# A change to a kernel

A Trainium2 kernel in Tile. Each change is traced through the code before it is run; then its result is given, and at the end why.

## The inputs

From the reference program:

~~~python
D_MODEL = 1024
BATCH = 1
SEQ = 256
DEPTH = 2
N_A_LAYERS = (DEPTH + 1) // 2
N_B_LAYERS = DEPTH - N_A_LAYERS
GDN_HEADS = 8
GDN_HEAD_DIM = 128
GDN_WIDTH = GDN_HEADS * GDN_HEAD_DIM
GDN_CONV = 4
GDN_CHUNK = 64
NSA_HEADS = 16
NSA_GROUPS = 4
NSA_HPG = NSA_HEADS // NSA_GROUPS
NSA_HEAD_DIM = 64
NSA_WIDTH = NSA_HEADS * NSA_HEAD_DIM
CMP_BLOCK = 32
CMP_STRIDE = 16
CMP_HIDDEN = 2 * NSA_HEAD_DIM
SEL_BLOCK = 64
TOP_N = 16
WINDOW = 512
Q_BLOCK = 128
N_BRANCHES = 3
N_KV_PARTS = 2 * N_BRANCHES
REL_BUCKETS = 32
REL_MAX_DIST = 128
MOE_GROUPS = 4
MOE_EXPERTS_PER_GROUP = 4
MOE_EXPERTS = MOE_GROUPS * MOE_EXPERTS_PER_GROUP
MOE_TOP_K = 2
MOE_HIDDEN = 256
DEEPNORM_ALPHA = (2 * DEPTH) ** 0.25
DEEPNORM_BETA = (8 * DEPTH) ** -0.25
LN_EPS = 1e-5
NORM_EPS = 1e-6
NEG_INF = -1e30
HEAD_DIM = 64
A_Q_HEADS = 8
A_KV_HEADS = 2
WINDOW_2 = 128
B_HEADS = 8
WIN_ROWS = 8
WIN_COLS = 16
QCOLS = 16
KCOLS = QCOLS + WIN_COLS
C_Q_HEADS = 8
C_KV_HEADS = 2
A_Q = A_Q_HEADS * HEAD_DIM
def setup_inputs(seed=0):
    out = dict(first_inputs(seed))
    for name, value in second_inputs(seed + 1).items():
        if name != "x":
            out[name + "_2"] = value
    return out
def setup_inputs(seed=0):
    import zlib
    import numpy as np
    out = dict(_drawn_inputs(seed))
    spreads = {}
    factors = {'gdn_norm_w': 8.0,
     'cmp_k_pos': 8.0,
     'cmp_v_pos': 3.503,
     'ln_mix_g': 2.679,
     'ln_ffn_g': 3.301,
     'moe_b_grp': 5.711,
     'moe_b_rt': 8.0,
     'ffn1_norm_2': 4.687,
     'mix_norm_2': 8.0,
     'sink_a_2': 8.0,
     'rpb_b_2': 4.922,
     'qnorm_c_2': 8.0,
     'knorm_c_2': 8.0,
     'ffn2_norm_2': 4.97,
     'final_norm_2': 2.734}
    for name, (base, spread) in spreads.items():
        noise = np.random.default_rng([zlib.crc32(name.encode()), seed]).standard_normal(out[name].shape)
        drawn = base * np.exp(spread * noise) if base else spread * noise
        out[name] = jnp.asarray(drawn.astype(out[name].dtype))
    for name, factor in factors.items():
        out[name] = (out[name] * factor).astype(out[name].dtype)
    return out
~~~

## The kernel

This version passes the check below. Parts that the changes do not touch are left out, as marked.

~~~python
import math
from contextlib import ExitStack
import numpy as np
import concourse.bass as bass
import concourse.tile as tile
from concourse import mybir
F32 = mybir.dt.float32
F32R = mybir.dt.float32r
I32 = mybir.dt.int32
AF = mybir.ActivationFunctionType
OP = mybir.AluOpType
AX = mybir.AxisListType
PSUM = bass.MemoryType.PSUM
D = 1024
KB = 8
T = 256
ALPHA = 4.0 ** 0.25
NEG = -1e30
# ... lines 19 to 24 stand in the diff
_o = 48
for _e in range(1, 17):
    if _e < 16:
        MOE_GU[_e] = _o
        _o += 32
    if _e > 1:
        MOE_DN[_e - 1] = _o
        _o += 16
VEC = {}
for _i, _n in enumerate(["lmg0", "lmb0", "lfg0", "lfb0", "lmg1", "lmb1", "lfg1", "lfb1",
                         "f1n0", "mxn0", "f2n0", "f1n1", "mxn1", "f2n1", "fin"]):
    VEC[_n] = 8 * _i
NVEC = 120
class K:
    def __init__(s, nc, tc, I, ctx):
        s.nc, s.tc, s.I = nc, tc, I
        pool = lambda name, bufs, **k: ctx.enter_context(tc.tile_pool(name=name, bufs=bufs, **k))
        s.cp = pool("const", 1)
        s.ring = pool("ring", 4)
        s.hp = pool("hres", 1)
        s.xp = pool("xsplit", 1)
        s.sp = pool("small", 2)
        s.dp = pool("dram", 1, space=bass.MemoryType.DRAM)
        s.ps = pool("ps", 5, space=PSUM)
        s.pg = pool("pg", 3, space=PSUM)
        s.W = I["W"]
        s.chunk = 0
        s.groups = []
        s.cur = None
        s.split_by = lambda g: "AV"
        s.ngroup = 0
        s.ahead = 2
        s.clock = 0
        s.queue = []
        s.pump = None
        s.ones = s.cp.tile([128, 128], F32, name="ones")
        nc.gpsimd.memset(s.ones, 1.0)
        s.mhalf = s.cp.tile([128, 3], F32, name="mhalf")
        nc.gpsimd.memset(s.mhalf, -0.5)
    def consts(s):
        s.ident = s.const("ident", [128, 128])
        s.vecs = s.const("vecs", [128, NVEC])
    def const(s, name, shape, pool=None, eng=None):
        t = (pool or s.cp).tile(shape, F32, name="c_" + name)
        (eng or s.nc.scalar).dma_start(t, s.I[name])
        return t
    def table(s, name):
        s.tc.keep_in_program_order(s.nc.scalar.preload_act_table_set(name))
    def bank(s, big=False):
        return (s.pg if big else s.ps).tile([128, 512], F32, name="bankg" if big else "bank")
    def later(s, n, fn):
        s.queue.append((s.clock + n, fn))
    def tick(s):
        s.clock += 1
        due = [q for q in s.queue if q[0] <= s.clock]
        s.queue = [q for q in s.queue if q[0] > s.clock]
        for _, fn in due:
            fn()
        if s.pump is not None:
            s.pump()
    def flush(s):
        while s.queue:
            s.clock += 1
            due = [q for q in s.queue if q[0] <= s.clock]
            s.queue = [q for q in s.queue if q[0] > s.clock]
            for _, fn in due:
                fn()
    @staticmethod
    def pipeline(units, lags):
        for n in range(len(units) + lags[-1]):
            for i, lag in enumerate(lags):
                if 0 <= n - lag < len(units):
                    units[n - lag][i]()
            yield
    def fill(s):
        nc = s.nc
        while len(s.groups) < s.ahead and s.chunk < 2 * s.W.shape[0]:
            c, half = divmod(s.chunk, 2)
            r = s.ring.tile([128, 1024], F32, name="wraw", bufs=RAW)
            nc.sync.dma_start(r, s.W[c][:, half * 1024:(half + 1) * 1024])
            s.chunk += 1
            wh = s.ring.tile([128, 1024], F32R, name="wh")
            wl = s.ring.tile([128, 1024], F32R, name="wl")
            by = s.split_by(s.ngroup)
            s.ngroup += 1
            if by[0] == "A":
                nc.scalar.activation(wh, r, AF.Copy)
            else:
                (nc.gpsimd if by[0] == "P" else nc.vector).tensor_copy(wh, r)
            (nc.gpsimd if by[1] == "P" else nc.vector).tensor_sub(wl, r, wh.bitcast(F32))
            s.groups.append((wh, wl))
    def nb(s, n=1):
        if s.cur is None or s.cur[1] == 8:
            s.fill()
            s.cur = [s.groups.pop(0), 0]
            s.fill()
        (wh, wl), b = s.cur
        assert b + n <= 8
        s.cur[1] = b + n
        sl = slice(b * 128, (b + n) * 128)
        return wh[:, sl], wl[:, sl]
    def mm3(s, out, w, x, start, stop, **k):
        (wh, wl), (xh, xl) = w, x
        mm = s.nc.tensor.matmul
        mm(out, wh, xh, start=start, stop=False, **k)
        mm(out, wh, xl, start=False, stop=False, **k)
        mm(out, wl, xh, start=False, stop=stop, **k)
    def tile1(s, kbs, x, N, tick=True, mid=False):
        ps = s.bank(True)
        for kb in range(kbs):
            s.mm3(ps[:, :N], s.nb(), x(kb), kb == 0, kb == kbs - 1)
# ... lines 136 to 143 left out
    def rsqrt(s, x, n, mul, eps, out=None):
        v = s.nc.vector
        P = x.shape[0]
# ... lines 147 to 154 left out
        y = out if out is not None else s.sp.tile([128, n], F32, name="rs_y%d" % n)[:P]
# ... lines 156 to 158 left out
        for _ in range(3):
# ... lines 160 to 165 left out
    def split(s, x, h, l, eng=None):
        s.nc.scalar.activation(h, x, AF.Copy)
        s.nc.vector.tensor_sub(l, x, h.bitcast(F32))
    def vec(s, name, kb):
        return s.vecs[:, VEC[name] + kb:VEC[name] + kb + 1]
    def residual_norm(s, tiles_, h, g, b, alpha=ALPHA, meta=None):
        nc = s.nc
        V, A, G, PE = nc.vector, nc.scalar, nc.gpsimd, nc.tensor
        r = h[:, :, :T]
        two = lambda x: x.unsqueeze(1).to_broadcast([128, 2, T])
        pb, pv = s.bank(), s.bank()
        cm = s.np.tile([128, T], F32, name="ln_c", bufs=1)
        a1 = s.np.tile([128, 2, T], F32, name="ln_a1", bufs=1)
        a2 = s.np.tile([128, 2, T], F32, name="ln_a2", bufs=1)
# ... lines 180 to 182 left out
        def sums(x, i, last=False):
            for t in range(2):
                PE.matmul(pv[:, 2 * i + t:2 * i + t + 1], x[:, t * 128:(t + 1) * 128], s.ones[:, 0:1],
                          start=n[0] == 0, stop=last, skip_group_check=True)
                n[0] += 1
# ... lines 188 to 191 left out
        def halfway():
            A.activation(cm, pb[:, :T], AF.Copy, scale=2.0 / D)
# ... lines 194 to 201 left out
            V.tensor_add(a1, r[:, 0:2], r[:, 2:4])
            G.tensor_add(a2, q0, q1)
        for m, ps in tiles_:
            w = ps.shape[1] // T
            rm = r[:, m:m + w]
            ps = ps.rearrange("p (a b) -> p a b", a=w)
            if m < 4:
                V.scalar_tensor_tensor(rm, rm, alpha, ps, op0=OP.mult, op1=OP.add)
                for k in range(m, m + w):
                    s.later(1, lambda k=k: total(k))
                if m + w == 4:
                    s.flush()
                    halfway()
                continue
            V.tensor_add(rm, rm, ps)
            if m + w == 6:
                q = squares(4, 2)
                V.tensor_add(a1, a1, r[:, 4:6])
                V.tensor_add(a1[:, 0], a1[:, 0], a1[:, 1])
                G.tensor_add(a2, a2, q)
                V.tensor_add(a2[:, 0], a2[:, 0], a2[:, 1])
                s.later(1, lambda: sums(a1[:, 0], 0))
                s.later(1, lambda: sums(a2[:, 0], 1))
            elif m >= 6:
                q = squares(m, w)
                f1, f2 = r[:, m], q[:, 0]
                if w == 2:
                    f1 = a1[:, 1]
                    V.tensor_add(f1, r[:, 6], r[:, 7])
                    V.tensor_add(f2, f2, q[:, 1])
                s.later(1, lambda f1=f1: sums(f1, 0, m + w == 8))
                s.later(1, lambda f2=f2: sums(f2, 1, m + w == 8))
        s.flush()
        st = s.np.tile([128, 4, 2], F32, name="ln_st", bufs=1)
        mu, nv, va, mr = (st[:, i] for i in range(4))
        V.tensor_scalar(mu, pv[:, 0:2], 1.0 / D, None, op0=OP.mult)
        V.scalar_tensor_tensor(nv, mu, -1.0, mu, op0=OP.mult, op1=OP.mult)
        V.tensor_scalar(nv, nv, 1e-5, None, op0=OP.add)
        V.scalar_tensor_tensor(va, pv[:, 2:4], 1.0 / D, nv, op0=OP.mult, op1=OP.add)
        rs = s.np.tile([128, 2], F32, name="ln_rs", bufs=1)
        G.tensor_tensor(rs, va, s.mhalf[:, :2], op=OP.pow)
        V.tensor_mul(mr, mu, rs)
        pr = s.bank()
        for t in range(2):
            s.rows(pr[:, t * 128:(t + 1) * 128], rs[:, t:t + 1])
            s.rows(pr[:, T + t * 128:T + (t + 1) * 128], mr[:, t:t + 1])
        if meta is None:
            xh = s.xp.tile([128, KB, 272], F32R, name="xh", tag="xh")
            xl = s.xp.tile([128, KB, 272], F32R, name="xl", tag="xl")
        for k in range(0, KB, 2):
            y = s.np.tile([128, 2, T], F32, name="ln_y", tag="ln_sq")
            for sl in ([slice(0, 1), slice(1, 2)] if k == 0 else [slice(0, 2)]):
# ... lines 254 to 257 left out
                for j in range(sl.start, sl.stop):
                    kb = k + j
                    gv, bv = s.vec(g, kb), s.vec(b, kb)
                    if meta is None:
# ... lines 262 to 267 left out
        return h if meta is not None else (h, xh, xl)
    def gdn(s):
        nc, I, tc = s.nc, s.I, s.tc
        V, A, G, PE = nc.vector, nc.scalar, nc.gpsimd, nc.tensor
        f4 = lambda t: t.rearrange("p a b -> p (a b)")
        with ExitStack() as ctx:
            one = ctx.enter_context(tc.tile_pool(name="gdn", bufs=1))
            two = ctx.enter_context(tc.tile_pool(name="gdn2", bufs=2))
# ... lines 276 to 279 left out
            for k in range(0, KB, 2):
                A.dma_start(h[:, k:k + 2, :T], I["xT"][:, k:k + 2])
            s.fill()
            wab = s.const("w_ab", [128, KB, 16], one)
            rowsb = one.tile([128, 16], F32, name="gdn_rows")
            A.dma_start(rowsb, I["gdn_rows"].to_broadcast([128, 16]))
# ... lines 286 to 292 left out
            for k in range(0, KB, 2):
                s.split(h[:, k:k + 2, :T], xh[:, k:k + 2, :T], xl[:, k:k + 2, :T])
            X = lambda kb: (xh[:, kb, :T], xl[:, kb, :T])
            tile_ = lambda: s.tile1(KB, X, T, mid=True)
            at = lambda n, fn: s.later(n - s.clock, fn)
# ... lines 298 to 340 left out
            def decay_rows(hh):
                pg = s.bank()
                for j in range(2):
                    for t in range(2):
                        c = t * 8 + hh + j
                        o = (j * 2 + t) * 128
                        s.rows(pg[:, o:o + 128], gc[:, c:c + 1])
                        V.scalar_tensor_tensor(E[:, hh + j, t], pg[:, o:o + 128], ngc[:, c:c + 1], gneg,
                                               op0=OP.add, op1=OP.add)
                ev = E[:, hh:hh + 2].rearrange("p a b c -> p (a b c)")
                A.activation(ev, ev, AF.Exp)
                if hh == 6:
# ... lines 353 to 361 left out
            def conv_taps(m, ps, c=None):
                c = two.tile([128, T], F32, name="g_conv", bufs=3) if c is None else c
# ... lines 364 to 369 left out
            def sumsq(x, dst, hd, when):
                sq = two.tile([128, T], F32, name="g_sq", bufs=3)
# ... lines 372 to 376 left out
                s.later(when, go)
# ... lines 378 to 389 left out
            def key_a(hd):
# ... lines 391 to 393 left out
                kbs[hd] = two.tile([128, T], F32, name="g_kb", bufs=3)
                V.tensor_mul(kbs[hd], fm[:, hd], pb[:, :T])
            def key_b(hd):
                kb_ = kbs[hd]
                pk = s.bank()
                for t in range(2):
                    sl = slice(t * 128, (t + 1) * 128)
                    PE.matmul(pk[:, sl], fm[:, hd, sl], kb_[:, sl], start=True, stop=True)
                    PE.transpose(pk[:, 256 + t * 128:384 + t * 128], fm[:, hd, sl], s.ident)
                for t in range(2):
                    c = t * 8 + hd
                    sl = slice(t * 128, (t + 1) * 128)
# ... lines 406 to 410 left out
            W = one.tile([128, 16, 16], F32, name="W")
# ... lines 412 to 417 left out
            def invert():
                packed = lambda n: scr[n].rearrange("m d j i -> d m (j i)")
                spread = lambda n: scr[n].rearrange("m d j i -> (d j) m i")
                for d_ in range(8):
                    sl = slice(d_ * 16, d_ * 16 + 16)
                    A.dma_start(scr[0, :, d_].rearrange("m j i -> j m i"), kk16[sl, :, sl])
                A.dma_start(W.rearrange("p j i -> p (j i)"), packed(0))
                with tc.high_priority(offset=400):
                    for j in range(15):
                        n = 15 - j
                        wv = W[:, j, j + 1:16].unsqueeze(2).to_broadcast([128, n, j + 1])
# ... lines 429 to 432 left out
                    V.tensor_copy(W, Ti.rearrange("p a b -> p b a"))
                    A.dma_start(packed(2), f4(W))
# ... lines 435 to 438 left out
                    for q in range(4):
                        for dst, src, eng in ((Tbd, Tc, V), (Xbd, Xc, G if q % 2 else V)):
                            sl = slice(q * 4, q * 4 + 4)
# ... lines 442 to 445 left out
            q4 = lambda: two.tile([128, 4, 128], F32, name="g_q4", bufs=10)
# ... lines 447 to 457 left out
            def merge_x(q, lv):
                cs = slice(q * 4, q * 4 + 4)
# ... lines 460 to 480 left out
            def query_a(hd):
# ... lines 482 to 487 left out
                qe = kbs[hd] = two.tile([128, T], F32, name="g_kb", bufs=3)
                V.tensor_mul(qe, qn, pb[:, T:])
            def query_b(hd):
                pb = s.bank()
                for t in range(2):
                    c = t * 8 + hd
                    sl = slice(t * 128, (t + 1) * 128)
# ... lines 495 to 509 left out
            def scan_v(gr, n):
                t, c = divmod(n, 2)
                pr = slice(c * 64, c * 64 + 64)
                if c == 0:
                    pvn[gr] = s.bank()
                    vn[gr, t] = q4()
                    for i in range(4):
                        hd = gr * 4 + i
                        PE.matmul(pvn[gr][:, i * 128:(i + 1) * 128], Xbd[:, hd * 2 + t], vb[:, hd, t], start=i == 0,
                                  stop=False, skip_group_check=True)
                if n:
                    for i in range(4):
                        PE.matmul(pvn[gr][pr, i * 128:(i + 1) * 128], nwT[:, gr * 4 + i, t, pr], St[gr, n][:, i],
                                  start=False, stop=True, skip_group_check=True)
                V.tensor_copy(f4(vn[gr, t][pr]), pvn[gr][pr, :])
            def scan_s(gr, n):
                t, c = divmod(n - 1, 2)
                pr = slice(c * 64, c * 64 + 64)
# ... lines 528 to 538 left out
            def scan_o(gr, t):
                po = s.bank()
                for i in range(4):
                    PE.matmul(po[:, i * 128:(i + 1) * 128], vn[gr, t][:, i], qkT[:, gr * 4 + i, t], start=i == 0,
                              stop=False, skip_group_check=True)
                for c in range(2):
                    if 2 * t + c:
                        for i in range(4):
                            o = i * 128 + c * 64
                            PE.matmul(po[:, o:o + 64], St[gr, 2 * t + c][:, i],
                                      qd[:, gr * 4 + i, t, c * 64:c * 64 + 64], start=False, stop=True,
                                      skip_group_check=True)
# ... lines 551 to 567 left out
            def out_b(hd):
                G.tensor_mul(oT[:, hd], oT[:, hd], sz[:, hd])
                s.split(oT[:, hd], oh[:, hd, :T], ol[:, hd, :T])
# ... lines 571 to 596 left out
            for m in range(8):
                c = conv_taps(16 + m, tile_())
                silu(c, c)
                s.later(2, lambda m=m, c=c: value(m, c))
# ... lines 601 to 629 left out
    def moe(s, layer, h, xh, xl):
        nc, I, tc = s.nc, s.I, s.tc
        V, A, G, PE = nc.vector, nc.scalar, nc.gpsimd, nc.tensor
        f2 = lambda t: t.rearrange("p a b -> p (a b)")
        first = MOE_AT[layer]
        meta = s.const("metaT", [128, KB, 16]) if layer == 1 else None
        with ExitStack() as ctx:
            one = ctx.enter_context(tc.tile_pool(name="moe%d" % layer, bufs=1))
            two = ctx.enter_context(tc.tile_pool(name="moe2%d" % layer, bufs=2))
            wr = one.tile([128, KB, 20], F32, name="m_wr")
            A.dma_start(wr, I["moe_r"][layer])
            br = one.tile([128, 20], F32, name="m_br")
            A.dma_start(br, I["moe_b"][layer].to_broadcast([128, 20]))
            it8 = s.const("iota", [128, 4], one)
            tri = s.const("tri", [128, 128], one)
            slots = s.const("slots", [128, CAP], one)
            slotp = s.const("slotp", [128, 1], one)
            fold = s.const("fold", [128, CAP], one)
            X = lambda kb: (xh[:, kb, :T], xl[:, kb, :T])
# ... lines 649 to 657 left out
            def logits(k0, k1):
                for kb in range(k0, k1):
                    for t in range(2):
                        PE.matmul(pl[:, t * 20:t * 20 + 20], h[:, kb, t * 128:(t + 1) * 128], wr[:, kb],
                                  start=kb == 0 and t == 0, stop=kb == KB - 1, skip_group_check=True)
# ... lines 663 to 699 left out
            OH = one.tile([128, 2, 16, CAP], F32R, name="m_oh", tag="m_oh")
            gcol = one.tile([128, 16], F32, name="m_gcol")
            cnt = one.tile([1, 1], I32, name="m_cnt")
            gover = tl("gover", 16)
            def places():
# ... lines 705 to 713 left out
                for e0 in range(0, 16, 4):
                    sl = slice(e0, e0 + 4)
                    V.tensor_tensor(OH[:, :, sl], slots.unsqueeze(1).unsqueeze(1).to_broadcast([128, 2, 4, CAP]),
                                    posm[:, :, sl].unsqueeze(3).to_broadcast([128, 2, 4, CAP]), op=OP.is_equal)
                mx = one.tile([128, 1], F32, name="m_cmax")
                V.reduce_max(mx, pp[:, 33:48], axis=AX.X)
                V.tensor_copy(cnt, mx[0:1])
                s.split(gate, gs[:, :, :, 0], gs[:, :, :, 1])
                V.scalar_tensor_tensor(gover, posm, float(CAP), gate, op0=OP.is_ge, op1=OP.mult)
            gs = one.tile([128, 2, 16, 2], F32R, name="m_gs")
            pgc = s.bank()
            def slot_gate(e):
                for t in range(2):
                    PE.matmul(pgc[:CAP, 2 * e:2 * e + 2], OH[:, t, e], gs[:, t, e], start=e == 1 and t == 0,
                              stop=e == 15 and t == 1, skip_group_check=True)
            def slot_gates_out():
# ... lines 730 to 736 stand in the diff
                    PE.transpose(pt[:, k * 128:(k + 1) * 128], h[:, half * 4 + k, t * 128:(t + 1) * 128], s.ident)
                sl = slice(half * 512, half * 512 + 512)
                s.split(pt, XT[:, t, 0, sl], XT[:, t, 1, sl])
            XG = {}
            def gather(q, kb):
                if kb == 0:
                    XG[q] = two.tile([128, KB, 3, 2 * CAP], F32R, name="m_xg")
                pg = s.bank()
                w = 3 * CAP
                for part in range(2):
                    for t in range(2):
                        PE.matmul(pg[:, part * w:(part + 1) * w], XT[:, t, part, kb * 128:(kb + 1) * 128],
                                  f2(OH[:, t, 3 * q + 1:3 * q + 4]), start=t == 0, stop=t == 1)
                o = XG[q][:, kb].rearrange("p e (b s) -> p b e s", b=2)
                i = pg[:, :2 * w].rearrange("p (b e s) -> p b e s", b=2, e=3)
# ... lines 752 to 760 left out
            s.later(2, lambda: to_tokens(0, 0))
            s.later(2, lambda: to_tokens(1, 0))
            s.later(3, lambda: logits(0, 4))
            s.later(4, router)
            s.later(5, lambda: to_tokens(0, 1))
            s.later(5, lambda: to_tokens(1, 1))
            def dense_in(blocks):
                pg, pu = s.bank(True), s.bank(True)
                for kb in range(KB):
                    wh, wl = blocks(4)
                    for c in range(4):
                        o = (pg, pu)[c // 2][:, (c % 2) * T:(c % 2 + 1) * T]
                        sl = slice(c * 128, c * 128 + 128)
                        s.mm3(o, (wh[:, sl], wl[:, sl]), X(kb), kb == 0 and c % 2 == 0, kb == KB - 1, skip_group_check=True)
                    if blocks == s.nb and kb % 2:
                        s.tick()
                return pg, pu
            def gate_rows(gate_, e):
                pgt = s.bank()
                for t in range(2):
                    s.rows(pgt[:, t * 128:(t + 1) * 128], gate_[:, t, e:e + 1])
                return pgt[:, :T].unsqueeze(1).to_broadcast([128, 2, T])
            def dense_hidden(pg, pu, gr=None):
                sg = two.tile([128, 2, T], F32, name="m_sg", tag="m_gu")
                hh = two.tile([128, 2, T], F32R, name="m_hh", bufs=1)
                hl = two.tile([128, 2, T], F32R, name="m_hl", bufs=1)
                A.activation(f2(sg), pg, AF.Silu)
                if gr is not None:
                    V.tensor_mul(sg, sg, gr)
                V.tensor_mul(f2(sg), f2(sg), pu)
                s.split(sg, hh, hl)
                return hh, hl
            s.table("exp_and_others")
            pg, pu = dense_in(s.nb)
            s.tick()
            s.table("silu_and_others")
            hh, hl = dense_hidden(pg, pu)
            py0 = []
            for m in range(0, 8, 2):
                ps = s.bank(m < 4)
                for k in range(2):
                    for f in range(2):
                        s.mm3(ps[:, k * T:(k + 1) * T], s.nb(), (hh[:, f], hl[:, f]), k == 0 and f == 0, f == 1,
                              skip_group_check=True)
                py0.append(ps)
# ... lines 806 to 808 left out
            V.tensor_copy(g0, gate_rows(gate, 0)[:, 0])
            gr = g0.unsqueeze(1).to_broadcast([128, 2, T])
            for m in range(0, 8, 2):
                y = two.tile([128, 2, T], F32, name="m_y0", tag="m_gu")
# ... lines 813 to 829 left out
            def gu_out(e):
                gu = two.tile([128, 512], F32, name="m_gu")
                A.activation(gu, GUs[e], AF.Copy)
                GUs[e] = gu
            def selector(e):
# ... lines 835 to 837 left out
                Sel[e] = two.tile([128, T], F32R, name="m_sel", bufs=8)
                V.tensor_scalar(Sel[e], pb[:, :T], slotp, None, op0=OP.is_equal)
            def hidden(e):
                pt = s.bank()
                for c in range(4):
                    PE.matmul(pt[:, c * CAP:(c + 1) * CAP], GUs[e][:, c * 128:(c + 1) * 128], fold, start=True, stop=True)
                sg = two.tile([128, 2, CAP], F32, name="m_ssg")
                hd = two.tile([128, 2, 2 * CAP], F32R, name="m_shd")
                A.activation(f2(sg), pt[:, :2 * CAP], AF.Silu)
                V.tensor_mul(f2(sg), f2(sg), pt[:, 2 * CAP:4 * CAP])
                s.split(sg, hd[:, :, :CAP], hd[:, :, CAP:])
                HDs[e] = hd
            def down(e):
                py = [s.bank(True), s.bank(True)]
                for f in range(2):
                    wh, wl = s.nb(8)
                    for b in range(2):
                        sl = slice(b * 512, b * 512 + 512)
                        PE.matmul(py[b], HDs[e][:, f], wh[:, sl], start=f == 0, stop=False)
                        PE.matmul(py[b], HDs[e][:, f], wl[:, sl], start=False, stop=f == 1)
                gc = gcol[:, e:e + 1]
                for b in range(2):
                    yh = two.tile([128, 512], F32R, name="m_yh%d" % b, bufs=5)
                    yl = two.tile([128, 512], F32R, name="m_yl%d" % b, bufs=5)
                    A.activation(yh, py[b], AF.Copy, scale=gc)
                    V.scalar_tensor_tensor(yl, py[b], gc, yh.bitcast(F32), op0=OP.mult, op1=OP.subtract)
                    Ys[e, b] = yh, yl
            def combine(es, m, w=1):
                ps = s.bank()
                for k in range(w):
                    sl = slice(((m + k) % 4) * 128, ((m + k) % 4) * 128 + 128)
                    for e in es:
                        for i in range(2):
                            PE.matmul(ps[:, k * T:(k + 1) * T], Ys[e, m // 4][i][:, sl], Sel[e],
                                      start=k == 0 and e == es[0] and i == 0, stop=e == es[-1] and i == 1,
                                      skip_group_check=w == 2)
                return ps[:, :w * T]
            def put_back(n):
                for es, m in todo[:n]:
# ... lines 877 to 882 stand in the diff
                    q, u = (e - 1) // 3 + 1, (e - 1) % 3
                    gate_up(e, 0, 2)
                if e > 1:
                    hidden(e - 1)
                    selector(e - 1)
                if e < 16:
                    for i in range(3):
                        kb = 3 * u + i
                        if q < 5 and kb < KB:
                            gather(q, kb)
                        gate_up(e, 2 * i + 2, 2 * i + 4)
                        put_back(1)
                    gu_out(e)
                else:
                    put_back(8)
                if e > 1:
# ... lines 899 to 930 stand in the diff
                for m in range(0, 8, 2):
                    ps = combine(range(13, 16), m, 2)
                    s.tick()
                    yield m, ps
            return s.residual_norm(last(), h, "lfg%d" % layer,
                                   "lfb%d" % layer, 1.0, meta)
    def nsa(s, h, xh, xl):
        nc, I = s.nc, s.I
        V, A, G, PE = nc.vector, nc.scalar, nc.gpsimd, nc.tensor
        X = lambda kb: (xh[:, kb, :T], xl[:, kb, :T])
        with ExitStack() as ctx:
            one = ctx.enter_context(s.tc.tile_pool(name="nsa", bufs=1))
            two = ctx.enter_context(s.tc.tile_pool(name="nsa2", bufs=2))
            TB = one.tile([128, 16, 2, 128], F32, name="n_tb", tag="n_tb")
            A.dma_start(TB, I["t5"])
            caus = s.const("caus", [128, 128], one)
            G.tensor_add(TB[:, :, 0], TB[:, :, 0], caus.unsqueeze(1).to_broadcast([128, 16, 128]))
            cb = one.tile([128, 2, 16, 16], F32, name="n_cb")
            A.dma_start(cb, I["t5c"])
# ... lines 950 to 953 left out
            A.dma_start(c1, I["cmp_k1"])
            c2 = one.tile([128, 16, 128], F32, name="n_c2")
            A.dma_start(c2, I["cmp_v1"])
# ... lines 957 to 961 left out
            for j in range(2):
                G.memset(KP[j][:, 4], 0.0)
                A.dma_start(KP[j][:, 4, 0:16], I["cmp_pos"][j])
            for m, ps in s.linear(range(4), KB, X, T):
                j, gp = divmod(m, 2)
# ... lines 967 to 1003 left out
            sg = one.tile([128, 2, 16, 3], F32, name="n_sg")
            def gates():
                pg = s.bank()
                for t in range(2):
                    for kb in range(KB):
                        PE.matmul(pg[:, t * 48:t * 48 + 48], h[:, kb, t * 128:(t + 1) * 128], wg[:, kb],
                                  start=kb == 0, stop=kb == KB - 1)
                sgf = sg.rearrange("p a b c -> p (a b c)")
                A.activation(sgf, pg[:, :96], AF.Exp, scale=-1.0)
                V.tensor_scalar(sgf, sgf, 1.0, None, op0=OP.add)
                V.reciprocal(sgf, sgf)
            for j in range(2):
                s.later(1 + j, lambda j=j: hidden(j))
            s.later(3, compressed)
            s.later(4, gates)
            for m, ps in s.linear(range(4), KB, X, T):
                br, gp = divmod(m, 2)
# ... lines 1021 to 1027 left out
            def cmp_softmax(gp):
                pcs = [s.bank() for _ in range(2)]
                for c in range(2):
                    for half in range(2):
                        for j in range(4):
                            pr = slice(half * 64, half * 64 + 64)
# ... lines 1034 to 1036 left out
                sl = slice(gp * 8, gp * 8 + 8)
# ... lines 1038 to 1050 left out
                V.tensor_mul(sm, sm, sg[:, :, sl, 0])
# ... lines 1052 to 1058 left out
                s.later(2, turn)
            po = {}
            def unit(j, c):
# ... lines 1062 to 1064 left out
                def scores():
                    P = st["P"] = two.tile([128, 2, 2, 256], F32, name="n_p", bufs=4)
                    mx = two.tile([128, 2, 2], F32, name="n_mx")
                    sm = two.tile([128, 2, 2], F32, name="n_sm")
                    for half in range(2):
                        pr = slice(half * 64, half * 64 + 64)
# ... lines 1071 to 1083 left out
                    V.tensor_mul(sm, sm, sg[:, c, 2 * j:2 * j + 2, 1:3])
# ... lines 1085 to 1088 left out
                def turn():
                    P = st["P"]
                    for half in range(2):
# ... lines 1092 to 1096 left out
                        PT = st[half] = two.tile([128, 512], F32, name="n_pt", bufs=4)
                        (A.copy if half else V.tensor_copy)(PT[:, :2 * nk], pt[:, :2 * nk])
                def values():
                    if c == 0:
                        po[j] = s.bank()
                    for half in range(2):
                        pr = slice(half * 64, half * 64 + 64)
# ... lines 1104 to 1110 left out
                    if c:
                        s.split(po[j][:, :T], Oh[:, j], Ol[:, j])
# ... lines 1113 to 1118 left out
            pvs = [s.bank(True) for _ in range(2)]
            for kb in range(KB):
                wh, wl = s.nb(4)
                for t in range(2):
                    sl = slice(t * 128, (t + 1) * 128)
# ... lines 1124 to 1136 left out
            for n, _ in enumerate(pipe):
                s.tick()
            return s.residual_norm(s.linear(range(8), KB, lambda kb: (Oh[:, kb], Ol[:, kb]), T), h, "lmg1", "lmb1")
    def open_second(s, ctx):
        nc, I = s.nc, s.I
        s.p2 = ctx.enter_context(s.tc.tile_pool(name="second", bufs=1))
# ... lines 1143 to 1147 left out
        s.half = s.const("half", [128, 2], s.p2)
        s.sinkr = s.p2.tile([128, 2, 8], F32, name="sinkr")
        nc.scalar.dma_start(s.sinkr.rearrange("p a b -> p (a b)"), I["sink_r"].to_broadcast([128, 16]))
        s.sinkm = s.const("sink_m", [128, 2, 2], s.p2)
        s.qkn = s.const("qkn", [128, 2, 4], s.p2)
    def load_rpb(s, l):
        nc = s.nc
        bt = s.p2.tile([128, 8, 2, L], F32, name="bt")
        nc.scalar.dma_start(bt, s.I["rpb"][l])
# ... lines 1157 to 1161 left out
    def rms_tile(s, st, h, kb, g, adder=None):
# ... lines 1163 to 1169 left out
        if kb == 0:
            st["acc"] = s.p2.tile([128, L], F32, name="rms_acc")
            nc.gpsimd.tensor_mul(st["acc"], h[:, kb], h[:, kb])
        else:
            sq = s.p2.tile([128, L], F32, name="sq", bufs=4)
            nc.gpsimd.tensor_mul(sq, h[:, kb], h[:, kb])
            (adder or nc.gpsimd).tensor_add(st["acc"], st["acc"], sq)
# ... lines 1177 to 1183 left out
        def sums():
            for b, o in enumerate((0, 128, 144)):
                nc.tensor.matmul(ss[:, b:b + 1], st["acc"][:, o:o + 128], s.ones[:, 0:1], start=True, stop=True)
        if kb == KB - 1:
            s.later(1, sums)
    def rms_rows(s, st):
        rs = s.rsqrt(st["ss"][:, :3], 3, 1.0 / D, 1e-6)
# ... lines 1191 to 1193 left out
        rb = s.p2.tile([128, L], F32, name="rb", bufs=2)
        s.nc.vector.tensor_copy(rb, pb[:, :L])
        return rb
    def ffn(s, l, k, st, h, nxt):
        nc, I = s.nc, s.I
        V, A, G = nc.vector, nc.scalar, nc.gpsimd
        with ExitStack() as ctx:
            one = ctx.enter_context(s.tc.tile_pool(name="ffn%d%d" % (l, k), bufs=1))
            two = ctx.enter_context(s.tc.tile_pool(name="ffn2%d%d" % (l, k), bufs=3))
            s.table("silu_and_others")
            xh, xl = st["xh"], st["xl"]
            X = lambda kb: (xh[:, kb], xl[:, kb])
            hh = one.tile([128, 22, L], F32R, name="f_hh")
            hl = one.tile([128, 22, L], F32R, name="f_hl")
            for j in range(22):
                pg, pu = s.tile1(KB, X, L), s.tile1(KB, X, L)
# ... lines 1210 to 1213 left out
                V.tensor_mul(g, pg, rb)
                A.activation(g, g, AF.Silu)
                V.tensor_mul(u, pu, rb)
                G.tensor_mul(g, g, u)
                s.split(g, hh[:, j], hl[:, j])
            st = {}
            for m, ps in s.linear(range(8), 22, lambda kb: (hh[:, kb], hl[:, kb]), L):
# ... lines 1221 to 1223 left out
    def mixer(s, l, st, h, bt, nxt):
        nc, I = s.nc, s.I
        V, A, G, PE = nc.vector, nc.scalar, nc.gpsimd, nc.tensor
        with ExitStack() as ctx:
            one = ctx.enter_context(s.tc.tile_pool(name="mx%d" % l, bufs=1))
            two = ctx.enter_context(s.tc.tile_pool(name="mx2%d" % l, bufs=2))
            s.table("exp_and_others")
            xh, xl = st["xh"], st["xl"]
            X = lambda kb: (xh[:, kb], xl[:, kb])
            lin = lambda: s.tile1(KB, X, L)
            f2 = lambda t: t.rearrange("p a b -> p (a b)")
# ... lines 1235 to 1251 left out
            O = [two.tile([128, 2, 4, L], F32R, name="x_o", bufs=3) for _ in range(3)]
            def to_tokens(ps, dst):
# ... lines 1254 to 1261 left out
                s.later(1, go)
            def rope(ps, out, rot, cos, sin, sc=None, sq=None):
                x = two.tile([128, L], F32, name="x_x")
                if sc is None:
# ... lines 1266 to 1268 left out
                if sq is not None:
# ... lines 1270 to 1277 left out
                s.later(1, go)
            rqs = {}
            def key_norm(sqk, kraw):
# ... lines 1281 to 1292 left out
                s.later(1, go)
# ... lines 1294 to 1304 left out
            def soft(rows_, nk, mask, sink, rq):
# ... lines 1306 to 1309 left out
                for i, pq in enumerate(rows_):
                    p = Pb[pn[0] % NP]
                    pn[0] += 1
                    ps_.append(p)
                    if mask is not None:
# ... lines 1315 to 1318 left out
                if sink is not None:
                    V.tensor_tensor(mx, mx, sink, op=OP.max)
                if rq is not None:
# ... lines 1322 to 1324 left out
                for i, (p, pq) in enumerate(zip(ps_, rows_)):
                    A.activation(p[:, :nk], p[:, :nk] if mask is not None else pq[:, :nk], AF.Exp,
                                 bias=mx[:, i:i + 1], scale=rq[:, i:i + 1] if rq is not None else 1.0,
                                 accum_out=sm[:, i:i + 1])
                if sink is not None:
# ... lines 1330 to 1336 left out
            def turned(p, nk, evac):
                pt = s.bank()
                if nk == L:
                    for b in range(3):
                        PE.transpose(pt[:96, b * 128:(b + 1) * 128], p[:, b * 96:(b + 1) * 96], s.ident)
                    PT = two.tile([96, 3, 128], F32, name="x_pt", bufs=4)
                    evac(f2(PT), pt[:96, :384])
                else:
                    PE.transpose(pt[:16, :128], p[:, :16], s.ident)
                    PT = two.tile([16, 1, 128], F32, name="x_pt16")
                    evac(f2(PT), pt[:16, :128])
                return PT
            po = {}
            def attend(br, q, k, v):
                oh, ol = O[br][:, 0], O[br][:, 1]
                def scores(pq, out, j, hf, tok, nk, **kw):
                    pr = slice(hf * 64, hf * 64 + 64)
                    PE.matmul(pq[out, :nk], q(j)[pr, tok], k(j)[pr, :nk], start=True, stop=True, **kw)
                def meta(u):
                    nk = 16 if br == 1 else L
                    st = {}
                    def probs():
                        pq = s.bank()
                        for i in range(4):
                            scores(pq, slice(32 * i, 32 * i + 32), 2 * u + i // 2, i % 2, slice(0, 32), nk,
# ... lines 1362 to 1367 left out
                    def values():
# ... lines 1369 to 1376 left out
                        js = slice(2 * u, 2 * u + 2)
                        s.split(pm[:, :32].rearrange("p (j q) -> p j q", j=2), oh[:, js, 0:16], ol[:, js, 0:16])
                    return probs, turn, values
                def unit(j, c):
                    st = {}
                    tok = slice(16 + c * 128, 144 + c * 128)
                    def probs():
                        pqs = []
                        for hf in range(2):
                            pq = s.bank()
                            scores(pq, slice(0, 128), j, hf, tok, L)
                            pqs.append(pq)
# ... lines 1389 to 1393 left out
                    def values():
# ... lines 1395 to 1401 left out
                        if c:
                            s.split(o[:, :T], oh[:, j, 16:], ol[:, j, 16:])
# ... lines 1404 to 1431 left out
            s.later(1, lambda: query_norm(sqs))
            mh = one.tile([128, KB, L], F32R, name="x_mh", tag="qkb")
            ml = None
            for br in range(3):
                ob = lambda kb: (O[br][:, 0, kb], O[br][:, 1, kb])
                for m in range(8):
                    t = two.tile([128, L], F32, name="x_t", bufs=2)
                    V.tensor_mul(t, lin(), rb)
                    A.activation(t, t, AF.Tanh, scale=0.5)
                    pu = s.tile1(4, ob, L)
                    if br == 0:
                        V.scalar_tensor_tensor(merged[:, m], t, 1.0, pu, op0=OP.add, op1=OP.mult)
                    else:
                        V.scalar_tensor_tensor(t, t, 1.0, pu, op0=OP.add, op1=OP.mult)
                        G.tensor_add(merged[:, m], merged[:, m], t)
                    if br == 2:
                        if ml is None:
                            ml = two.tile([128, 2, 4, L], F32R, name="x_ml", tag="x_o", bufs=3).rearrange("p a b t -> p (a b) t")
                        s.split(merged[:, m], mh[:, m], ml[:, m])
# ... lines 1451 to 1458 left out
        st = {}
# ... lines 1460 to 1473 left out
def tiles(w):
    k, m = w.shape
    return w.reshape(k // 128, 128, m // 128, 128).transpose(2, 0, 1, 3).reshape(-1, 128, 128)
def ktiles(w):
    k, m = w.shape
# ... lines 1479 to 1490 left out
def kxn(w):
    k, n = w.shape
    return np.ascontiguousarray(w.reshape(k // 128, 128, n).transpose(1, 0, 2))
def layout(i):
# ... lines 1495 to 1509 left out
    W = [tiles(w[:, perm])]
    o["gdn_rows"] = np.concatenate([i["gdn_dt_bias"][0], i["gdn_a_log"][0]])[None]
    o["normw"] = i["gdn_norm_w"][0][:, None]
    W.append(tiles(i["gdn_w_o"][0]))
    t = np.arange(128)
    same = t[:, None] // 64 == t[None] // 64
# ... lines 1516 to 1524 left out
    o["slots"] = np.broadcast_to(np.arange(CAP, dtype=f), (128, CAP))
    o["slotp"] = (t % CAP)[:, None]
    o["fold"] = (t[:, None] % CAP == np.arange(CAP)[None]).astype(f)
# ... lines 1528 to 1534 left out
    W += experts(0)
# ... lines 1536 to 1540 left out
    W += [tiles(w[:, np.concatenate([part(p) for p in (0, 1, 2, 4)])]), tiles(wi[:, qp[:512]]),
# ... lines 1542 to 1544 left out
    W.append(tiles(i["nsa_w_o"][0][qp]))
    W += experts(1)
# ... lines 1547 to 1566 left out
    cols = lambda base, hs: np.concatenate([base + ar(hd * 64, hd * 64 + 64) for hd in hs])
# ... lines 1568 to 1570 left out
    for l in range(2):
        W += ffn(l, 1)
# ... lines 1573 to 1578 left out
        W.append(tiles(w[:, np.concatenate(perm)]))
        rp = cols(0, gq)
        wb = i["w_branch_2"][l]
        for br in range(3):
            gt = tiles(w[:, 3072 + 1024 * br:4096 + 1024 * br]).reshape(8, 8, 128, 128)
            up = tiles(wb[br] if br == 1 else wb[br][rp]).reshape(8, 4, 128, 128)
            W.append(np.concatenate([gt, up], 1).reshape(-1, 128, 128))
        W += [tiles(i["w_out_2"][l])] + ffn(l, 2)
    o["W"] = stream(W)
# ... lines 1588 to 1600 left out
    for n, sz in ((0, 32), (1, 16)):
# ... lines 1602 to 1605 left out
        src.append(k)
# ... lines 1607 to 1611 left out
    st = np.clip(c - 8, 0, 48)
# ... lines 1613 to 1627 left out
def program(nc, tc, I, out):
    with ExitStack() as ctx:
        k = K(nc, tc, I, ctx)
        with tc.tile_pool(name="norm", bufs=2) as k.np:
# ... lines 1632 to 1637 left out
def kernel(**inputs):
# ... lines 1639 to 1642 left out
    aps = {n: nc.dram_tensor(n, a.shape, F32, kind="ExternalInput").ap() for n, a in arrays.items()}
# ... lines 1644 to 1648 left out
    return np.ascontiguousarray(o.transpose(2, 1, 0).reshape(1, T, D))
~~~

## The check

Each version is built for the chip and then run in the instruction-level simulator with its race detector on. The run must end, and the outputs must be finite and agree with the reference within bounds. A version can fail by a data race, a semaphore race, a deadlock, NaN or inf, wrong values, a read of memory that it has not written, or a refusal by the build. The simulator fills memory that was never written with NaN and refuses most reads of bytes that still belong to an earlier tile. Tile gives a tile its slot at its first write; tiles of one tag take their slots in the order in which the code first writes them, while other ready work may be reordered; a deadlock over slots is found when the kernel is built.

## Change 1, to the kernel above

~~~diff
--- before.py
+++ after.py
@@ -19,6 +19,7 @@
 L = 272
 LP = 288
 CAP = 64
+AT = 15
 RAW = 6
 MOE_AT = (20, 82)
 MOE_GU, MOE_DN = {0: 0}, {0: 32}
@@ -730,7 +731,7 @@
                 pv = pgc[:CAP, 2:32].rearrange("p (e b) -> p e b", b=2)
                 for b in range(2):
                     V.reduce_sum(gcol[b * CAP:(b + 1) * CAP, 1:16], pv, axis=AX.X)
-            XT = one.tile([128, 2, 2, D], F32R, name="m_xt")
+            XT = one.tile([128, 2, 2, D], F32R, name="m_xt", tag="m_xt")
             def to_tokens(t, half):
                 pt = s.bank()
                 for k in range(4):
@@ -877,6 +878,37 @@
                     ps = combine(es, m)
                     V.tensor_add(h[:, m, :T], h[:, m, :T], ps)
                 del todo[:n]
+            def overflow():
+                ET = mybir.EngineType
+                rc = nc.values_load(cnt, (ET.PE, ET.DVE, ET.Activation), min_val=0, max_val=T,
+                                    skip_runtime_bounds_check_because="a count of tokens")
+                with tc.If(rc > CAP):
+                    overflowed()
+            def overflowed():
+                acc = [s.bank() for _ in range(4)]
+                for e in range(1, 16):
+                    st = {}
+                    def blocks(n):
+                        i = st["i"]
+                        if i % 8 == 0:
+                            raw = one.tile([128, 1024], F32, name="o_raw", tag="m_oh")
+                            t_ = one.tile([128, 2, 1024], F32R, name="o_w", tag="m_xt")
+                            b0 = st["base"] + i
+                            A.dma_start(raw, s.W[first + b0 // 16][:, (b0 % 16) * 128:(b0 % 16) * 128 + 1024])
+                            st["w"] = t_[:, 0], t_[:, 1]
+                            s.split(raw, *st["w"])
+                        st["i"] = i + n
+                        sl = slice((i % 8) * 128, (i % 8 + n) * 128)
+                        return [w_[:, sl] for w_ in st["w"]]
+                    st.update(i=0, base=MOE_GU[e])
+                    pg, pu = dense_in(blocks)
+                    hh, hl = dense_hidden(pg, pu, gate_rows(gover, e))
+                    st.update(i=0, base=MOE_DN[e])
+                    for f, m in [(f, m) for f in range(2) for m in range(8)]:
+                        s.mm3(acc[m // 2][:, (m % 2) * T:(m % 2 + 1) * T], blocks(1), (hh[:, f], hl[:, f]),
+                              e == 1 and f == 0 and m % 2 == 0, e == 15 and f == 1, skip_group_check=True)
+                for m in range(8):
+                    V.tensor_add(h[:, m, :T], h[:, m, :T], acc[m // 2][:, (m % 2) * T:(m % 2 + 1) * T])
             todo = []
             for e in range(1, 17):
                 if e < 16:
@@ -899,32 +931,8 @@
                     down(e - 1)
                     if e % 3 == 1 and e < 16:
                         todo += [(range(e - 3, e), m) for m in range(8)]
-            rc = nc.values_load(cnt, min_val=0, max_val=T, skip_runtime_bounds_check_because="a count of tokens")
-            with tc.If(rc > CAP):
-                acc = [s.bank() for _ in range(4)]
-                for e in range(1, 16):
-                    st = {}
-                    def blocks(n):
-                        i = st["i"]
-                        if i % 8 == 0:
-                            raw = one.tile([128, 1024], F32, name="o_raw", tag="m_oh")
-                            t_ = two.tile([128, 2, 1024], F32R, name="o_w", tag="m_xg")
-                            b0 = st["base"] + i
-                            nc.sync.dma_start(raw, s.W[first + b0 // 16][:, (b0 % 16) * 128:(b0 % 16) * 128 + 1024])
-                            st["w"] = t_[:, 0], t_[:, 1]
-                            s.split(raw, *st["w"])
-                        st["i"] = i + n
-                        sl = slice((i % 8) * 128, (i % 8 + n) * 128)
-                        return [w_[:, sl] for w_ in st["w"]]
-                    st.update(i=0, base=MOE_GU[e])
-                    pg, pu = dense_in(blocks)
-                    hh, hl = dense_hidden(pg, pu, gate_rows(gover, e))
-                    st.update(i=0, base=MOE_DN[e])
-                    for f, m in [(f, m) for f in range(2) for m in range(8)]:
-                        s.mm3(acc[m // 2][:, (m % 2) * T:(m % 2 + 1) * T], blocks(1), (hh[:, f], hl[:, f]),
-                              e == 1 and f == 0 and m % 2 == 0, e == 15 and f == 1, skip_group_check=True)
-                for m in range(8):
-                    V.tensor_add(h[:, m, :T], h[:, m, :T], acc[m // 2][:, (m % 2) * T:(m % 2 + 1) * T])
+                if e == AT:
+                    overflow()
             s.split_by = lambda g: "AV"
             assert not todo
             def last():
~~~

### Trace

1. Hunks in order.
 - Constant `AT = 15` is added.
 - `XT` in pool `one` gets the explicit tag `m_xt`; its shape is unchanged, 2*2*1024*4 = 16384 bytes per partition.
 - `overflow()` and `overflowed()` are defined before the expert loop. `values_load` now names PE, DVE and Activation. The body is the old one, except that `o_w` moves from `two`/`m_xg` to `one`/`m_xt` and the raw load moves from `nc.sync` to `A`.
 - The old block after the loop is removed, and `if e == AT: overflow()` is placed at the end of trip 15. Tags touched inside are `m_oh`, `m_xt`, `m_gu`, `m_hh`, `m_hl`, `bank` and `bankg`.

2. Tag sizes. `o_w` is [128, 2, 1024] of 4 bytes, 8192 bytes, under the 16384 of `XT`. `o_raw` is 4096 bytes, under `OH` at 2*16*64*4 = 8192. The `m_xg` slot stays at KB*3*128*4 = 12288. No slot grows, so space does not change.

3. Is `XT` dead when `o_w` takes its only slot? The last printed readers of `XT` are the matmuls in `gather`. In the loop, `q, u = (e - 1) // 3 + 1, (e - 1) % 3`. Trip 1 gives q=1, u=0 and kb 0, 1, 2. Trip 12 gives q=4, u=2 and kb 6, 7, 8, of which `kb < KB` stops 8. Trips 13 to 15 give q=5, which `q < 5` stops. The last reader is therefore in trip 12, before the call at trip 15. Closed by `if q < 5 and kb < KB`.

4. Is `OH` dead when `o_raw` takes `m_oh`? `gather` ends at trip 12. `slot_gate` feeds `gcol`, which `down` already scales by from expert 1. What remains is `selector(15)`, in trip 16, after the body. Its lines 835 to 837 are left out. The printed line compares `pb[:, :T]` with `slotp`, the slot number per partition, so `pb` holds positions rather than the one-hot values. The printed lines show no late `OH` read.

5. What is live across the new place? Trip 15 runs `hidden(14)`, `selector(14)`, the `gate_up(15)` calls, `put_back(1)` three times, `gu_out(15)`, `down(14)`, then the body. `gu_out` sets `GUs[15]` to an SBUF tile of tag `m_gu`, which has two slots, and `hidden(15)` reads it only in trip 16. The body asks for `sg` with `tag="m_gu"` fifteen times. Can this deadlock?

6. With `gu(15)` in one slot, the other belonged to `gu(14)`, whose last reader is the fold matmul in `hidden(14)`, before the body. Body expert 1 takes that slot. Its last readers are the two halves of `s.split(sg, hh, hl)`, both inside expert 1, so expert 2 can take the same slot. A strict rotation would instead send expert 2 to the slot of `gu(15)` and close a cycle. Slots come from a free pool, however. The removed block needed this as well: `acc` holds four of the five `bank` slots while `gate_rows` takes and returns the fifth fifteen times. One free slot suffices. Before the change both slots were free, so this is the narrowest place.

7. PSUM banks. `acc` takes four of `ps`'s five and `gate_rows` takes the fifth. Open banks at the call would starve them. Combine banks in trip 15 end with `V.tensor_add(h..., ps)`. The bank of `hidden(14)` ends with its Silu and `tensor_mul`, and that of `selector(14)` with its `is_equal`. `pgc` is drained by `slot_gates_out` before `gcol` is used. In `pg`, three banks: `gu_out(15)` has evacuated the gate-up bank, and `down(14)`'s two end with the ACT and DVE reads. `dense_in` needs two. No wait points past the body.

8. Ring and Y tiles. The body calls `dense_in(blocks)`, and `if blocks == s.nb` is false, so it makes no tick and takes no stream group; expert 15's weights remain the next ones for `down(15)`. `todo` received 8 items at the end of trip 13; trips 14 and 15 take three each and leave 2. `Ys` then holds experts 10 to 14, exactly five per tag. Trip 16's `put_back(8)` frees 10 to 12 before `down(15)` writes. The body allocates no `m_yh`, `m_yl` or `m_sel`, so this count is untouched.

9. The block walk. For gate-up, `blocks(4)` sees i = 0, 4, 8, ..., 28, with a new tile at 0, 8, 16 and 24. For down, `blocks(1)` sees i = 0..15, with new tiles at 0 and 8. The matmuls on the old pair are written before the next tile is asked for, so one slot makes the loads serial but not circular. Every `MOE_GU` and `MOE_DN` base after 48 is a multiple of 16, and `b0 % 16` is 0 or 8, so columns end at 2048. Bytes of `o_raw` come from the DMA, then ACT and DVE write `o_w` before PE reads it.

10. Do all engines of the body hold the condition? `s.split` uses scalar and vector; `dense_hidden` uses A and V; `mm3` uses tensor; the raw load is now `A.dma_start`, which leaves SP out. Nothing printed in the body calls `G` or `nc.sync`. `gate_rows` calls `s.rows`, whose lines are left out. It writes a PSUM bank, which the Trainium skill's PSUM page says GpSimd and DMA cannot reach, so its final writer is PE, ACT or DVE. All three are named.

11. The raw load on ACT: same shape and dtype, F32 to F32, so no cast. The Trainium skill's DMA page allows plain copies from SP or ACT. Its next write waits for the ACT copy and the DVE subtract of the previous raw; both precede it. SP may keep prefetching stream groups during the body, into `wraw` slots disjoint from `m_oh`. Could DMA completion counts of SP and ACT be confused when the branch is skipped? Tile generates those semaphores and serves both queues; the printed lines do not show how a branch limited to three engines is balanced. This stays as residual risk, without a faulting line.

12. Values. The body reads `xh`, `xl`, `gover` and the weights, none of which trips 15 or 16 write. Its last lines add to `h` on DVE, as `put_back` does, and the tokens' matrices were taken from `h` far earlier by `to_tokens` and `logits`. Moving one summand ahead of the last combines only changes rounding. `acc` starts at `e == 1 and f == 0 and m % 2 == 0`: the odd half finds its bits cleared by the even half's start and overwrites, as the PSUM page describes, and nobody else owns those banks. Silu stays in the set the loop already uses.

13. `cnt` is written by `V.tensor_copy(cnt, mx[0:1])` in `places`, well before trip 15, and its shape and dtype are unchanged. The call happens once per layer, as `e == AT` holds for one trip only.

14. Weighing. No certain fault was found. The riskiest new access is `sg` under `m_gu` beside the live `GUs[15]`; it closes because each `sg` ends at `s.split(sg, hh, hl)`, returning the free slot. The reuse of `XT` closes by `q < 5`. The engine-limited branch with its ACT loads is the remaining uncertainty. The forecast is that the version passes.

Verdict before the run: it passes the check (chance of passing: 76 in 100).

### Result

The version deadlocked.

~~~text
DeadlockException: Deadlock detected!
Tile m_sg_4926 (needed by I-4800, BassTileConditionalBlock from kernel.py::885) is waiting for a slot of tag 'm_gu' of pool 'moe20' (bufs=2); only 1 of that tag's slots is held (by m_gu_4763), but this control-flow block can't start until as many are free as its body uses.
Tile wh_7867 (needed by I-7869, InstActivation from kernel.py::112) is waiting for a slot of tag 'wh' (without tag= or offset=, a tile's tag is its name) of pool 'ring' (bufs=4); all of that tag's slots are held by wh_4769, wh_4779, wh_7654, wh_7664.
Tile wraw_8119 (needed by I-8120, InstDMACopy from kernel.py::105) is waiting for a slot of tag 'wraw' (without tag= or offset=, a tile's tag is its name) of pool 'ring' (bufs=6); all of that tag's slots are held by wraw_7865, wraw_7900, wraw_7935, wraw_7970, wraw_8009, wraw_8064.
If the tiles on a line above must be live at the same time, raise bufs= for their tag or give some of them another tag.
  line 1653, in kernel: with tile.TileContext(nc) as tc:
~~~

## Trying a fix

The block I-4800 is the body of `tc.If(rc > CAP)`. Its tile `m_sg_4926` lacks a slot of `m_gu` in pool `moe20`: one of the two is held by `m_gu_4763`, and the block starts only when as many are free as its body uses. `gu_out(15)` fills `m_gu` in trip 15, and `hidden(15)` reads it in trip 16, behind the block. `if e == AT:` with `AT = 15` put the block between them; step 6's free slot is not enough. The stalled `wh` and `wraw` lines come downstream. The body's `sg` needs a tag wholly free there. `m_xg` fits: the last gather group serves experts 13 to 15, so its last readers are likely the `gate_up(15)` calls. More `m_gu` slots could raise the body's demand too.

~~~diff
--- before.py
+++ after.py
@@ -782,6 +782,6 @@
                     s.rows(pgt[:, t * 128:(t + 1) * 128], gate_[:, t, e:e + 1])
                 return pgt[:, :T].unsqueeze(1).to_broadcast([128, 2, T])
-            def dense_hidden(pg, pu, gr=None):
-                sg = two.tile([128, 2, T], F32, name="m_sg", tag="m_gu")
+            def dense_hidden(pg, pu, gr=None, tag="m_gu"):
+                sg = two.tile([128, 2, T], F32, name="m_sg", tag=tag)
                 hh = two.tile([128, 2, T], F32R, name="m_hh", bufs=1)
                 hl = two.tile([128, 2, T], F32R, name="m_hl", bufs=1)
@@ -903,5 +903,5 @@
                     st.update(i=0, base=MOE_GU[e])
                     pg, pu = dense_in(blocks)
-                    hh, hl = dense_hidden(pg, pu, gate_rows(gover, e))
+                    hh, hl = dense_hidden(pg, pu, gate_rows(gover, e), "m_xg")
                     st.update(i=0, base=MOE_DN[e])
                     for f, m in [(f, m) for f in range(2) for m in range(8)]:
~~~

The body no longer asks for `m_gu`, so `GUs[15]` may stay live across it. Its `sg` takes 2048 bytes in an `m_xg` slot of 12288, so no pool grows. Both `m_xg` slots should be free after `gate_up(15)`, and no later gather wants them. The banks, `m_oh`, `m_xt`, `m_hh` and `m_hl` should also be free. A late `OH` reader in left-out lines, or the three-engine branch, remains a smaller risk. Chance of passing: 82 in 100.

The patched version was refused by the build.

~~~text
ValueError: tc.If if_I-4800: instruction I-36361 in arm block tile_context_49_kernel_if_I-4800_false executes on engine SP, but the condition value is only available on Activation, DVE, PE — engines without the condition value skip the If's arms entirely, so this work would never execute and anything synchronizing with it would deadlock at the join. Make the condition value available on SP (e.g. values_load(..., engines=...) or alloc_registers(..., engines=...) that include it), or move this work out of the If.
  line 1653, in kernel: with tile.TileContext(nc) as tc:
~~~

### A second try, on top of the first

The run shows that the first cause held: no line about `m_gu` is left, and the build now reaches a second fault that the deadlock hid. Instruction I-36361 stands on SP in the false arm of `if_I-4800`, while the condition value is on Activation, DVE and PE only. The line of the change that sets it off is the tuple `(ET.PE, ET.DVE, ET.Activation)`. The kernel writes no `Else`, so Tile made that instruction; likely it balances, when the body is skipped, the completion counts of the body's `A.dma_start(raw, ...)`. Step 11 left just this balance open. Issuing the load on ACT therefore did not remove SP from the conditional. A repair has to give SP the condition. Naming `ET.SP` does so and still leaves GpSimd out.

~~~diff
--- before.py
+++ after.py
@@ -881,5 +881,5 @@
             def overflow():
                 ET = mybir.EngineType
-                rc = nc.values_load(cnt, (ET.PE, ET.DVE, ET.Activation), min_val=0, max_val=T,
+                rc = nc.values_load(cnt, (ET.PE, ET.DVE, ET.Activation, ET.SP), min_val=0, max_val=T,
                                     skip_runtime_bounds_check_because="a count of tokens")
                 with tc.If(rc > CAP):
~~~

With `ET.SP` in the tuple, SP reads `cnt` and enters the arms, so the refused instruction can run. No tile, slot or value changes. SP's stream loads are now placed before or after the block; that is an order which Tile resolves, as it did for the removed block. The message names one instruction only, so one on GpSimd could still show, though no printed line of the body uses that engine. That risk weighs less than the cure. Chance of passing: 85 in 100.

The patched version passed the check.

The pass bears out that the body's `sg` could not share the two slots of `m_gu` with the live `GUs[15]`, and that SP lacked the condition value; the patched version was not run on a chip. The second try's "has to" is too strong: the message also offers moving SP's work out of the `If`. It cures both faults. It gives up the change's attempt to keep SP out of the branch, on which step 11's prefetch during the body rested. That `m_xg` is free rested on left-out lines 813 to 829; what the SP instruction does stays unproven.

## Why change 1 failed

A Tile `If` is scheduled as one discrete unit, so a tile written before it and read after it takes a slot away from the whole body. Before the change the `If` followed trip 16, when `hidden(15)` had read its tile.

The second rule: an engine without the condition skips both arms, so it may carry no work in either. The old `values_load` named no engines, which likely covered all.

On a chip. The build stops while the instructions are being ordered, so no program exists and nothing reaches a chip.

The trace in hindsight. Step 5 reached the place and asked the right question. Step 6 closed it with "One free slot suffices", as if the body's tiles took slots one at a time, like loose instructions. The proof offered, that `gate_rows` reuses the fifth `bank` slot, proves nothing here: with `acc` the body uses all five, and all five could be free. Step 7's "No wait points past the body" covered PSUM only, while `GUs[15]`, read in trip 16, was such a wait. Step 14 repeated the error.

Step 10 counted the engines of the written body only, and took the raw load on ACT to leave SP out; the arm for the skipped branch was not counted. Step 11 came nearest, asking how a skipped branch limited to three engines is balanced, but left that as residual risk.

Step 8 overcounts two tags, `m_yh0` and `m_yl0`. By the end of trip 15 six of the eight items are done, so `m` 0 to 3 have released block 0 of experts 10 to 12. Only block 1 holds five; block 0 peaks at four in trip 14.

To carry over. When a Tile `If` block is placed or moved, list for each tag its body uses the tiles written before it and read after it. The slots left must be as many as the body uses, as the message states: here one was not enough, although each `sg` is dead before the next is written. When its engines are limited, count also the work that Tile puts into the arm nobody wrote.
